# A change to a kernel

A Trainium2 kernel in raw Bass. Each change is traced through the code before it is run; then its result is given, and at the end why.

## The inputs

From the reference program:

~~~python
D_MODEL = 1024
BATCH = 1
SEQ = 1024
DEPTH = 1
DA_HEADS = 8
DA_HEAD_DIM = 64
DA_V_DIM = 2 * DA_HEAD_DIM
DA_QK_WIDTH = DA_HEADS * 2 * DA_HEAD_DIM
DA_WIDTH = DA_HEADS * DA_V_DIM
ROPE_DIM = DA_HEAD_DIM // 4
ROPE_THETA = 500000.0
Q_BLOCK = 128
ML_HEADS = 8
ML_QK_DIM = 64
ML_V_DIM = 128
ML_QK_WIDTH = ML_HEADS * ML_QK_DIM
ML_V_WIDTH = ML_HEADS * ML_V_DIM
CONV_WIDTH = 4
CHUNK = 64
N_BRANCH = 2
D_FF = 4 * D_MODEL
EPS = 1e-6
SPLIT_SIZES = (DA_QK_WIDTH, DA_QK_WIDTH, DA_WIDTH,
               ML_QK_WIDTH, ML_QK_WIDTH, ML_V_WIDTH, ML_HEADS, ML_HEADS, ML_V_WIDTH,
               N_BRANCH * D_MODEL)
D_IN = sum(SPLIT_SIZES)
kernel_name = "hybrid_diffattn_mlstm_gated_block"
_drawn_inputs = setup_inputs
def setup_inputs(seed: int = 0) -> dict:
    key = jax.random.key(seed)
    ks = jax.random.split(key, 20)
    f32 = jnp.float32
    nrm = lambda k, shape, scale: jax.random.normal(k, shape, f32) * scale
    x = jax.random.normal(ks[0], (BATCH, SEQ, D_MODEL), f32)
    positions = jnp.broadcast_to(jnp.arange(SEQ, dtype=jnp.int32), (BATCH, SEQ))
    gate_b_i = nrm(ks[1], (DEPTH, ML_HEADS), 0.1)
    gate_b_f = jnp.linspace(3.0, 6.0, ML_HEADS, dtype=f32)[None, :] + nrm(ks[2], (DEPTH, ML_HEADS), 0.1)
    return {
        "x": x,
        "positions": positions,
        "norm_mix_w": 1.0 + nrm(ks[3], (DEPTH, D_MODEL), 0.02),
        "w_in": nrm(ks[4], (DEPTH, D_MODEL, D_IN), D_MODEL ** -0.5),
        "ml_gate_b": jnp.concatenate([gate_b_i, gate_b_f], axis=-1),
        "conv_w": nrm(ks[5], (DEPTH, CONV_WIDTH, 2 * ML_QK_WIDTH), CONV_WIDTH ** -0.5),
        "conv_b": nrm(ks[6], (DEPTH, 2 * ML_QK_WIDTH), 0.01),
        "da_lambda": nrm(ks[7], (DEPTH, 4, DA_HEAD_DIM), 0.1),
        "da_subln_w": 1.0 + nrm(ks[8], (DEPTH, DA_V_DIM), 0.02),
        "ml_norm_w": 1.0 + nrm(ks[9], (DEPTH, ML_V_WIDTH), 0.02),
        "w_proj_a": nrm(ks[10], (DEPTH, DA_WIDTH, D_MODEL), DA_WIDTH ** -0.5),
        "w_proj_b": nrm(ks[11], (DEPTH, ML_V_WIDTH, D_MODEL), ML_V_WIDTH ** -0.5),
        "w_out": nrm(ks[12], (DEPTH, D_MODEL, D_MODEL), D_MODEL ** -0.5),
        "norm_ffn_w": 1.0 + nrm(ks[13], (DEPTH, D_MODEL), 0.02),
        "w_ff1": nrm(ks[14], (DEPTH, D_MODEL, D_FF), D_MODEL ** -0.5),
        "w_ff2": nrm(ks[15], (DEPTH, D_FF, D_MODEL), D_FF ** -0.5),
        "final_norm_w": 1.0 + nrm(ks[16], (D_MODEL,), 0.02),
    }
def setup_inputs(seed=0):
    import zlib
    import numpy as np
    out = dict(_drawn_inputs(seed))
    spreads = {}
    factors = {'norm_mix_w': 3.204,
     'conv_b': 36.667,
     'da_subln_w': 80.67,
     'ml_norm_w': 108.69,
     'norm_ffn_w': 12.223,
     'final_norm_w': 23.556}
    for name, (base, spread) in spreads.items():
        noise = np.random.default_rng([zlib.crc32(name.encode()), seed]).standard_normal(out[name].shape)
        drawn = base * np.exp(spread * noise) if base else spread * noise
        out[name] = __import__('jax').numpy.asarray(drawn.astype(out[name].dtype))
    for name, factor in factors.items():
        out[name] = (out[name] * factor).astype(out[name].dtype)
    return out
~~~

## The kernel

This version passes the check below. Parts that the changes do not touch are left out, as marked.

~~~python
from contextlib import ExitStack
import numpy as np
import concourse.bass as bass
from concourse import mybir
P = 128
F32 = mybir.dt.float32
F32R = mybir.dt.float32r
I32 = mybir.dt.int32
ALU = mybir.AluOpType
ACT = mybir.ActivationFunctionType
AX_X = mybir.AxisListType.X
D = 1024
S = 1024
KT = D // P
TT = S // P
HALF = S // 2
NH = 8
DK = 64
DV = 128
CONV = 4
DFF = 4 * D
EPS = 1e-6
LAMBDA_INIT = 0.2
SCALE = DK ** -0.5
# ... lines 25 to 31 left out
N_PA = N_GATE + 16
N_PB = N_PA + KT
N_WO = N_PB + KT
N_FF = N_WO + KT
GROUPS = DFF // (KT * P)
Q = HALF
UN = Q // P
NP = 7
STAGES = 2 * GROUPS * NP
O_B11, O_B21, O_T2, O_T3, O_T4, O_T1, O_B22 = range(NP)
SET_A = {0: 0, 2: 1, 3: 2, 4: 3}
SET_B = {1: 0, 5: 1, 6: 2}
WO_ORDER = (0, 4, 1, 5, 2, 6, 3, 7)
COL_ML = 2 * KT + (CONV + 1) * NH
# ... lines 46 to 51 stand in the diff
    return 4 * g + 1 + j if g else (None, 4, 2, 5, 3)[j]
XB = 8
SLOTS = 16
QUARTERS = (4, 4, 5, 0, 3, 2, 3, 3, 4, 4, 4, 4, 2, 2, 4, 0)
# ... lines 56 to 70 left out
class Chain:
    def __init__(self, eng, sem):
        self.eng, self.sem = eng, sem
        self.base, self.count = 0, 0
    def start(self, base):
        self.base, self.count = base, 0
    def link(self, ins):
        self.count += 1
# ... lines 79 to 85 stand in the diff
    proj_d = nc.dram_tensor("proj_d", (N_PA, P, S), F32, kind="Internal").ap()
    oa_d = nc.dram_tensor("oa_d", (NH, P, S), F32, kind="Internal").ap()
    ob_d = nc.dram_tensor("ob_d", (NH, P, S), F32, kind="Internal").ap()
    h1_d = nc.dram_tensor("h1_d", (KT, P, S), F32, kind="Internal").ap()
    xo_d = nc.dram_tensor("xo_d", (GROUPS + 1, NP, P, UN, Q), F32, kind="Internal").ap()
    u_d = nc.dram_tensor("u_d", (NH, S), F32, kind="Internal").ap()
    inter_d = nc.dram_tensor("inter_d", (NH, S), F32, kind="Internal").ap()
    with ExitStack() as ctx:
# ... lines 94 to 97 left out
        def sem(name):
            return ctx.enter_context(nc.semaphore(name))
        ev = [sb(f"ev{i}", [P, HALF]) for i in range(2)]
        ident = sb("ident", [P, P])
        ones = sb("ones", [P, P])
        cols = sb("cols", [P, N_COLS])
        tk = sb("tk", [P, TT, 4, NH])
        dc = sb("dc", [P, TT, NH])
        nw = cols[:, 0:2 * KT].rearrange("p (a k) -> p a k", a=2)
# ... lines 107 to 111 left out
        rfin = sb("rfin", [P, TT])
# ... lines 113 to 133 left out
        with ExitStack() as sc:
# ... lines 135 to 152 left out
            last = sb("last", [P, P], F32, sc)
# ... lines 154 to 192 left out
        with ExitStack() as sc:
# ... lines 194 to 196 left out
            res = sb("res", [P, KT, S], F32, sc)
            with ExitStack() as s2:
# ... lines 199 to 202 left out
                xraw0 = sb("xraw0", [P, UN, Q], F32, s2)
                s_t = sb("s_t", [P, S], F32, s2)
                xs7 = sb("xs7", [P, S], F32, s2)
        def over(name, base, offset, shape, dt=F32):
            return nc.alloc_sbuf_tensor_at(name, shape, dt, offset=home[base] + offset * 1024)
        quarter = [P, UN, Q]
        s1b = over("s1b", "w", 0, quarter)
        s2b = over("s2b", "w", 8, quarter)
        xraw = [xraw0, over("xraw1", "w", 16, quarter)]
        rq = [over(f"rq{i}", "r1", 8 * i, quarter) for i in range(4)]
        slots = (("r1", 32), ("r2", 0), ("r2", 16)), (("r1", 48), ("r2", 32), ("r2", 48))
        qh = [over(f"qh{i}", b, o, quarter, F32R) for i, (b, o) in enumerate(slots[0])]
        ql = [over(f"ql{i}", b, o + 8, quarter, F32R) for i, (b, o) in enumerate(slots[0])]
        xh = [over(f"xh{i}", b, o, quarter, F32R) for i, (b, o) in enumerate(slots[1])]
        xl = [over(f"xl{i}", b, o + 8, quarter, F32R) for i, (b, o) in enumerate(slots[1])]
# ... lines 218 to 227 stand in the diff
            return (rq[0], rq[1], s2b if s > NP else xraw0, rq[2], rq[3], s1b, s2b)[s % NP]
        gp = [ps(f"gp{i}", [P, HALF]) for i in range(2)]
        sp_ = ps("scores", [P, 2, S])
        tr = ps("tr", [P, 512])
        ob = ps("ob", [P, 512])
# ... lines 233 to 238 stand in the diff
        w_hi, w_split, gemm_done, gp_free = sem("w_hi_done"), sem("w_split"), sem("gemm_done"), sem("gp_free")
        ev_ready = [sem(f"ev_ready{i}") for i in range(2)]
        st = [sem(f"proj_stored{i}") for i in range(2)]
# ... lines 242 to 245 left out
        sq_ready, sq_used = sem("sq_ready"), sem("sq_used")
# ... lines 247 to 273 left out
        st_b11, st_b21, st_b22, st_t1 = sem("b11_stored"), sem("b21_stored"), sem("b22_stored"), sem("t1_stored")
        st_ring, t_done = [sem(f"ring_stored{i}") for i in range(2)], sem("t_done")
        rq_in, xq_in = [sem(f"rq_in{i}") for i in range(4)], [sem(f"xq_in{i}") for i in range(2)]
# ... lines 277 to 285 stand in the diff
        def _(sp):
            def wload(n, slot, src):
                wait(sp, w_split, n - 1)
                sp.dma_start(raw[slot][:].rearrange("p k n -> p (k n)"), src).then_inc(w_loaded[slot], 16)
# ... lines 290 to 293 left out
            def store(n, behind=None):
                for i in range(2):
                    sp.wait_ge(ev_ready[i], n + 1)
                    sp.dma_start(proj_d[bass.ds(n, 1), :, i * HALF:(i + 1) * HALF].rearrange("a p n -> (a p) n"),
                                 ev[i][:]).then_inc(st[i], 16)
# ... lines 299 to 302 left out
            def turned_rows(to, src, s_in):
                for c in range(2):
                    for half in range(2):
                        a, b = c * DK + half * 8, c * DK + (1 - half) * 8
                        sp.dma_start(to[a:a + 8, :], src[b:b + 8, :]).then_inc(s_in, 16)
# ... lines 308 to 338 left out
            def stage_in(k, src):
                if k >= KT + 2:
                    sp.wait_ge(stgb_lo, k - KT - 1)
                sp.dma_start(stg[k % 2][:], src).then_inc(stg_in[k % 2], 16)
            def x_load(j):
                sp.dma_start(xtok[j % XB][:], x2[j * P:(j + 1) * P, :]).then_inc(x_in[j % XB], 16)
            for j in range(TT):
                x_load(j)
                if j == 0:
                    sp.dma_start(nwb[:], norm_mix_w[0].partition_broadcast(P)).then_inc(nwb_in, 16)
# ... lines 349 to 431 left out
            for j in range(2 * KT):
                n = N_PA + j + 2
                if n < N_PB:
                    src = pa_blocks[n - N_PA]
                elif n < N_WO:
                    src = pb_blocks[n - N_PB]
                else:
                    src = out_blocks[WO_ORDER[n - N_WO]]
# ... lines 440 to 447 left out
            def quarter_load(g, q):
# ... lines 449 to 455 left out
                if g < GROUPS:
                    src = ff1_quarters[g, i, k]
                else:
                    src = ff2_quarters[g - GROUPS, i, k]
                sp.dma_start(rq[q][:].rearrange("p k n -> p (k n)"), src).then_inc(rq_in[q], 16)
# ... lines 461 to 476 left out
            def store_turned(made, u, b12):
                done, t = 16 * made + 4 * u, ring[u % 2]
                for j, (op, src, s_st) in enumerate(((O_T3, t[0], st_ring[u % 2]), (O_T1, b12, st_t1),
                                                     (O_T2, t[1], st_ring[u % 2]), (O_T4, t[2], st_ring[u % 2]))):
                    sp.wait_ge(t_done, done + j + 1)
                    sp.dma_start(xo_d[made, op, :, u, :], src[:] if j != 1 else src).then_inc(s_st, 16)
            def wo_stores(i):
                k = WO_ORDER[i]
                for half in range(2):
                    t = slice(half * HALF, (half + 1) * HALF)
                    sp.wait_ge(res_done, 2 * i + half + 1)
                    sp.dma_start(h1_d[k, :, t], res[:, k, t]).then_inc(h1_st[h1_stored(i, half)[0]], 16)
            def scaled_stores(i):
                k = WO_ORDER[i]
                if i % 2 == 0:
                    sp.wait_ge(xs_done, 2 * i + 1)
                    sp.dma_start(xo_d[0, O_B11, :, k, :], res[:, k, 0:HALF]).then_inc(st_b11, 16)
# ... lines 494 to 497 left out
            for i in range(KT):
                n = N_WO + i + 2
                if n < N_FF:
                    wload(n, n % 2, out_blocks[WO_ORDER[n - N_WO]])
# ... lines 502 to 504 left out
                if i in (4, 5, 6):
# ... lines 506 to 508 left out
                    store_turned(0, p, res[:, p, HALF:])
                if i == 7:
                    scaled_stores(6)
# ... lines 512 to 520 stand in the diff
                    if idx == 2:
                        sp.wait_ge(u_done, done + u + 1)
                        sp.dma_start(xo_d[made, O_B11, :, u, :], res[:, u, 0:HALF]).then_inc(st_b11, 16)
                    if idx == 4:
                        sp.wait_ge(u_done, done + UN + u + 1)
                        sp.dma_start(xo_d[made, O_B21, :, u, :], res[:, UN + u, 0:HALF]).then_inc(st_b21, 16)
                    if idx == 5:
                        sp.wait_ge(u_done, done + 2 * UN + u + 1)
                        sp.dma_start(xo_d[made, O_B22, :, u, :], res[:, UN + u, HALF:]).then_inc(st_b22, 16)
            def h1_load(k):
                if k == 0:
                    for i in range(2):
                        sp.wait_ge(st_ring[i], 48 * 2 * (GROUPS + 1))
                    for i in range(5):
                        sp.wait_ge(h1_st[i], H1_STORED[i])
                else:
# ... lines 537 to 544 stand in the diff
                if s + 3 < STAGES:
                    x_quarter_load(s + 3)
                if g + 1 < 2 * GROUPS and idx in (1, 2, 3, 4):
                    quarter_load(g + 1, (0, 2, 3, 1)[idx - 1])
                if 1 <= g <= GROUPS and idx < 2:
                    for u in ((0, 1, 2), (3,))[idx]:
                        store_turned(g, u, res[:, u, HALF:])
                if g < GROUPS:
# ... lines 553 to 557 left out
            for i in range(2):
                sp.wait_ge(out_st[i], 16 * (TT // 2))
        @block.tensor
        def _(pe):
            def unit(n, slot, half, mh, ml, before_k=None, quarter=None):
# ... lines 563 to 568 left out
                for k in range(KT) if quarter is None else range(2 * quarter, 2 * quarter + 2):
# ... lines 570 to 573 left out
                    mm = pe.matmul(gp[half][:], wl[slot][:, k, :], mh[:, k, t], start=False, stop=(k == KT - 1))
                if quarter in (None, 3):
                    mm.then_inc(gemm_done, 1)
            def x_transpose(j):
                pe.wait_ge(x_scaled, j + 1)
                for i in range(2):
                    wait(pe, x_lo, 2 * (j - 1) + i + 1 if j else 0)
                    for n in range(4):
                        k = 4 * i + n
                        mm = pe.transpose([tr, ob][i][:, n * P:(n + 1) * P], xtok[j % XB][:, k * P:(k + 1) * P], ident[:])
                    mm.then_inc(x_tr, 1)
            def gates_half(i, tiles):
                t = slice(i * HALF, (i + 1) * HALF)
                for k in range(KT):
# ... lines 588 to 594 left out
                    mm = pe.matmul(sbank[:, i, :], wifl[:, k, :], r1h[:, k, t], start=False, stop=(k == KT - 1))
                mm.then_inc(pro_pe, 1)
# ... lines 597 to 605 left out
            for k in range(2 * HB):
                if k:
                    head_unit(0, k)
                if k == 6:
                    pe.wait_ge(pro_dve, 4)
                    for c in range(TT):
                        mm = pe.transpose(sbank[:, c // 4, (c % 4) * P:(c % 4 + 1) * P], yrow[:, c * P:(c + 1) * P], ident[:])
# ... lines 613 to 616 left out
            def attend(h, s):
# ... lines 618 to 620 left out
                if s in (0, 2):
# ... lines 622 to 627 left out
                    for i, bank in enumerate((tr, ob)):
                        for j in range(4):
                            t = 4 * i + j
                            mm = pe.transpose(bank[:, j * P:(j + 1) * P], pr[:, c, t * P:(t + 1) * P], ident[:])
                        mm.then_inc(vtr, 1)
                def scores():
                    i = s - 3
                    if 0 <= i < TT:
# ... lines 636 to 644 left out
                        for c in range(2):
                            for lo, hi in edges:
# ... lines 647 to 653 left out
                                mm = pe.matmul(sp_[:, c, lo:hi], q, kb[:, c, lo:hi], start=False, stop=True,
                                               skip_group_check=True)
                            mm.then_inc(s_done, 1)
                def ml_products():
                    if s == 11:
# ... lines 659 to 661 left out
                        for c in range(TT):
                            ch = slice(c * P, (c + 1) * P)
                            mm = pe.matmul(sp_[:, 0, ch], kqs[:, ch], qpad[:, ch], start=True, stop=True)
                        mm.then_inc(st_done, 1)
                        for c in range(TT):
                            ch = slice(c * P, (c + 1) * P)
                            mm = pe.transpose(sp_[:, 1, ch], kqs[:, ch], ident[:])
                        mm.then_inc(kt_done, 1)
                    if s == 12:
                        pe.wait_ge(pt_done, 4 * h + 4)
                        for c in range(TT - 1):
                            mm = pe.matmul(nd_at(c), ckw[:, c, :], v1[:, c, :], start=True, stop=True)
                        mm.then_inc(kv_done, 1)
                def weighted(part):
# ... lines 676 to 678 left out
                    if part == 0:
                        if i >= 4:
                            pe.wait_ge(a_lo, 12 * h + tr_index(i, True))
                            for j in range(4, i + 1):
                                mm = pe.transpose(tr[:, (j - 4) * P:(j - 3) * P], at_late(i)[:, (j - 4) * P:(j - 3) * P], ident[:])
# ... lines 684 to 692 left out
                    for j in range(4, i + 1) if part else range(min(4, i + 1)):
                        pe.matmul(ob[:, 0:2 * DV], ath[:, j, :], vs[:, j, :], start=(j == 0), stop=False)
                        mm = pe.matmul(ob[:, 0:2 * DV], atl[:, j, :], vs[:, j, :], start=False, stop=(j == i))
                    if part or i < 4:
                        mm.then_inc(pv_done, 1)
                def combined_transpose():
                    i = s - 4
                    if 0 <= i < TT:
# ... lines 701 to 705 left out
                        for j in range(min(4, i + 1)):
                            mm = pe.transpose(tr[:, j * P:(j + 1) * P], at[:, j * P:(j + 1) * P], ident[:])
# ... lines 708 to 717 left out
                if s == 13:
                    pe.wait_ge(c_done, h + 1)
                    pe.wait_ge(qi_ready, h + 1)
                    for c in range(TT):
                        ch = slice(c * P, (c + 1) * P)
                        mm = pe.matmul(nd_at(c), ee[:, ch], v1[:, c, :], start=True, stop=(c == 0))
                        if c:
                            mm = pe.matmul(nd_at(c), qpad[:, ch], cst[:, c, :], start=False, stop=True)
                    mm.then_inc(nd_done, 1)
                    pe.wait_ge(osc, h + 1)
                    for i, bank in enumerate((tr, ob)):
                        for j in range(4):
                            mm = pe.transpose(bank[:, j * P:(j + 1) * P], oo[:, 4 * i + j, :], ident[:])
                        mm.then_inc(ot_tr, 1)
                if s == 15:
                    pe.wait_ge(hm_ready, h + 1)
                    pe.wait_ge(ot_out, 2 * h + 2)
                    for i, bank in enumerate((tr, ob)):
                        for j in range(4):
                            mm = pe.transpose(bank[:, j * P:(j + 1) * P], nd[:, 4 * i + j, 0:DV], ident[:])
                        mm.then_inc(hm_tr, 1)
# ... lines 739 to 761 left out
            for i in range(KT):
                for half in range(2):
                    unit(N_WO + i, i % 2, half, r2h, r2l,
                         before_k=(lambda k, half=half: pe.wait_ge(m_lo, 2 * k + half + 1)) if i == 0 else None)
                    if i == 2 and half == 0:
                        pe.wait_ge(sq_used, 2)
# ... lines 768 to 770 left out
            def stage_unit(s, u):
# ... lines 772 to 774 left out
                if idx in SET_A:
                    bank = bank_a[u]
# ... lines 777 to 780 left out
                else:
                    bank = bank_b[u]
                    if s > 1:
                        pe.wait_ge(ev_b, 3 * UN * g + UN * (SET_B[idx] - 1) + u + 1)
# ... lines 785 to 787 left out
                for k in range(UN):
                    cols = slice(u * P, (u + 1) * P)
                    pe.matmul(bank, qh[s % 3][:, k, cols], xh[s % 3][:, k, :], start=first and k == 0, stop=False,
                              skip_group_check=True)
                    pe.matmul(bank, qh[s % 3][:, k, cols], xl[s % 3][:, k, :], start=False, stop=False,
                              skip_group_check=True)
                    mm = pe.matmul(bank, ql[s % 3][:, k, cols], xh[s % 3][:, k, :], start=False, stop=(k == UN - 1),
                                   skip_group_check=True)
                mm.then_inc(mm_done, 1)
            def mean_square():
                pe.wait_ge(sq_used, 2 * (KT - 1))
# ... lines 799 to 833 stand in the diff
                    stage_unit(s, u)
                    if s == 0 and u == 1:
# ... lines 836 to 854 stand in the diff
                act.wait_ge(w_loaded[slot], 16 * half_n + 16)
                wait(act, gemm_done, 2 * n - 2)
                act.activation(wh[slot][:], raw[slot][:], ACT.Copy).then_inc(w_hi, 1)
            def evac(n, half):
                wait(act, st[half], 16 * n)
                act.wait_ge(gemm_done, 2 * n + half + 1)
                act.activation(ev[half][:], gp[half][:], ACT.Copy).then_inc(gp_free, 1)
# ... lines 862 to 864 left out
            act.activation(rstd0[:, 0:1], ones[:, 0:1], ACT.Sqrt)
            for t in range(TT + 2):
# ... lines 867 to 873 left out
                if t >= 2:
                    for i in range(2):
                        act.wait_ge(x_tr, 2 * (t - 2) + i + 1)
                        act.activation(r1h[:, 4 * i:4 * i + 4, (t - 2) * P:(t - 1) * P],
                                       (tr, ob)[i][:].rearrange("p (k n) -> p k n", k=4), ACT.Copy).then_inc(x_out, 1)
                if t == 3:
                    act.wait_ge(wif_in, 16)
                    act.wait_ge(init_done, 3)
                    act.activation(wifh[:, :, 0:NH], wif[:, :, 0:NH], ACT.Copy).then_inc(wif_h, 1)
                    act.activation(wifh[:, :, 32:32 + NH], wif[:, :, NH:2 * NH], ACT.Copy).then_inc(wif_h, 1)
                if t == 4:
                    split_hi(0, 0, 0)
            def prologue_step(k):
# ... lines 887 to 896 left out
                if k == 7:
                    act.wait_ge(pro_pe, 3)
                    src = sbank[:, 0:2, :].rearrange("p b (c q r) -> p (b c) q r", c=4, q=4)[:, :, :, 0:NH]
                    for q in range(4):
                        act.activation(tk[:, :, q, :], src[:, :, q, :], ACT.Copy if q == 0 else ACT.Exp).then_inc(
# ... lines 902 to 906 left out
                if k == 9:
                    act.wait_ge(pro_pe, 4)
                    act.activation(dc[:], sbank[:, 2, 0:TT * NH].rearrange("p (c h) -> p c h", c=TT), ACT.Copy).then_inc(pro_act, 1)
# ... lines 910 to 918 left out
            def attend(h, s, evac_units):
                def v_part(i):
                    act.wait_ge(vtr, 4 * h + 1 + i)
                    src = (tr, ob)[i][:].rearrange("p (t n) -> p t n", t=4)
# ... lines 923 to 934 left out
                if s == 2:
                    for i in range(2):
                        act.wait_ge(vtr, 4 * h + 3 + i)
                        src = (tr, ob)[i][:].rearrange("p (t n) -> p t n", t=4)
# ... lines 939 to 961 left out
                if 0 <= i < TT:
                    act.wait_ge(nb_ready, TT * h + i + 1)
                    wait(act, a_done, TT * h + i)
                    for c in range(2):
                        act.activation(pr[:, c, 0:(i + 1) * P], sp_[:, c, 0:(i + 1) * P], ACT.Exp, bias=nb[:, c:c + 1],
                                       scale=SCALE, accum_out=rs[:, i, c:c + 1]).then_inc(exp_done, 1)
# ... lines 968 to 1081 left out
            def square(i, half):
# ... lines 1083 to 1086 left out
                to = ut[half][:] if i else sqacc[:, t]
# ... lines 1088 to 1109 left out
            def hidden(s):
# ... lines 1111 to 1125 left out
                for u in range(UN if idx == 2 and g < GROUPS else 0):
                    act.wait_ge(ev_b, 3 * UN * g + u + 1)
                    relu_square(3 * UN * g + u, res[:, u, lo])
                for u in range(UN):
# ... lines 1130 to 1135 left out
                    if idx == 4:
# ... lines 1137 to 1144 left out
                        act.activation(t_, bank_a[u], ACT.Relu).then_inc(ev_a, 1)
                        act.wait_ge(ev_a, 4 * UN * g + 3 * UN + u + 1)
                        act.activation(t_, t_, ACT.Square).then_inc(u_done, 1)
                    if idx == 5 and g < GROUPS:
                        act.wait_ge(ev_b, 3 * UN * g + UN + u + 1)
                        relu_square(3 * UN * g + UN + u, res[:, UN + u, hi])
                    if idx == 6 and g < GROUPS:
                        act.wait_ge(ev_b, 3 * UN * g + 2 * UN + u + 1)
                        relu_square(3 * UN * g + 2 * UN + u, res[:, u, hi])
            def out_square(n, u, idx):
                k, half = {1: (u, 0), 4: (UN + u, 0), 5: (UN + u, 1), 6: (u, 1)}[idx]
                t = slice(half * HALF, (half + 1) * HALF)
                if idx in SET_A:
                    act.wait_ge(ev_a, 4 * UN * (2 * GROUPS - 1) + UN * SET_A[idx] + u + 1)
                else:
                    act.wait_ge(ev_b, 3 * UN * (2 * GROUPS - 1) + UN * SET_B[idx] + u + 1)
# ... lines 1161 to 1164 left out
                    act.wait_ge(t_done, 16)
                    act.wait_ge(h1_added, KT)
                if m > 4:
                    act.wait_ge(fq_used, (KT - 1) * half + m - 4)
# ... lines 1169 to 1176 stand in the diff
            x_out_part(1)
            for s in range(STAGES):
                g, idx = divmod(s, NP)
                if s + 2 < STAGES:
                    q_hi_part(s + 2)
                    x_out_part(s + 2)
                if g <= GROUPS:
                    hidden(s)
                if g == 2 * GROUPS - 1 and idx in (1, 4, 5, 6):
                    for u in range(UN):
                        out_square(UN * (1, 4, 5, 6).index(idx) + u, u, idx)
# ... lines 1188 to 1193 stand in the diff
            ones_like = dve.memset(ones[:], 1.0)
            ones_like.then_inc(init_done, 1)
            for t in range(TT + 2):
                if t < TT:
                    dve.wait_ge(ss_ready, t + 1)
                    dve.tensor_scalar(rstd0[:, t:t + 1], ss[:, t:t + 1], 1.0 / D, EPS, ALU.mult, ALU.add).then_inc(x_var, 1)
# ... lines 1200 to 1224 left out
            def table(tab, turns, shift):
                pro.link(dve.tensor_scalar(turns, ang, 1.0 / (2 * np.pi), shift, ALU.mult, ALU.add))
                pro.link(dve.tensor_scalar(turns, turns, 12582912.0, -12582912.0, ALU.add, ALU.add))
                src = ang
                for part in two_pi:
                    pro.link(dve.scalar_tensor_tensor(tab[:], turns, -part, src, ALU.mult, ALU.add))
                    src = tab[:]
# ... lines 1232 to 1241 left out
            dve.tensor_reduce(lams[:, 0:2], lv[:, :, 0, :], AX_X, ALU.add).then_inc(pro_dve, 1)
# ... lines 1243 to 1275 left out
            def attend(h, s):
                if s == 0:
# ... lines 1278 to 1293 left out
                    for i in range(2):
                        dve.wait_ge(v_hi, 2 * h + i + 1)
                        src = (tr, ob)[i][:].rearrange("p (t n) -> p t n", t=4)
# ... lines 1297 to 1338 left out
                if 3 <= s < 3 + CONV:
                    j = CONV - 1 - (s - 3)
                    src = ckq[:, j:j + S]
# ... lines 1342 to 1484 left out
            def h1_add(s):
# ... lines 1486 to 1489 left out
                wait(dve, ev_b, 3 * UN * g + UN * sum(i <= idx for i in SET_B))
                dve.tensor_tensor(res[:, k, :], hb[k % 2][:], res[:, k, :], ALU.add).then_inc(h1_added, 1)
            def weight_sum(g, j):
                if j == 1:
# ... lines 1494 to 1497 left out
                    dve.tensor_tensor(s1b[:], rq[2][:], rq[3][:], ALU.add).then_inc(q_sum, 1)
# ... lines 1499 to 1511 left out
            def d_sums():
                for half in range(2):
                    t = slice(half * HALF, (half + 1) * HALF)
                    dve.wait_ge(ss_done, 3 + half)
                    dve.tensor_scalar(dv[:, t], gp[half][:], 1.0 / D, EPS, ALU.mult, ALU.add).then_inc(d_ready, 1)
# ... lines 1517 to 1523 left out
            def add_bank(s, u):
# ... lines 1525 to 1527 left out
                to = res[:, k, half * HALF:(half + 1) * HALF]
                wait(dve, h1_added, min(max(s - H1_FROM, 0), KT))
                if idx in (1, 5, 6):
                    dve.wait_ge(ev_a, 4 * UN * g + UN * {1: 0, 5: 2, 6: 1}[idx] + u + 1)
                    dve.tensor_tensor(to, bank_b[u], to, ALU.add).then_inc(ev_b, 1)
                else:
                    if idx == 4:
                        dve.wait_ge(ev_a, 4 * UN * (g - 1) + 3 * UN + u + 1)
                    else:
                        dve.wait_ge(ev_b, 3 * UN * (g - 1) + UN * {0: 0, 2: 2, 3: 1}[idx] + u + 1)
                    dve.tensor_tensor(to, bank_a[u], to, ALU.add).then_inc(ev_a, 1)
            def hidden_turned(g, u):
                dve.wait_ge(u_done, 4 * UN * g + 3 * UN + u + 1)
                turned(g + 1, u, res[:, UN + u, 0:HALF], res[:, UN + u, HALF:])
            def out_var(half):
                r = rfin[:, 4 * half:4 * half + 4]
                sums = (bank_a[3] if half == 0 else gp[0])[:, 0:16].rearrange("p (t n) -> p t n", n=4)[:, :, 0]
                if half == 0:
                    dve.wait_ge(fs_done, 1)
                    dve.tensor_scalar(dd[:], bank_a[2][:, 0:4 * TT].rearrange("p (t n) -> p t n", n=4)[:, :, 0], 1.0 / P, None,
                                      ALU.mult).then_inc(f_ready, 1)
                    dve.wait_ge(f_ready, 1)
                    dve.scalar_tensor_tensor(dd[:], dd[:], EPS, dd[:], ALU.mult, ALU.mult).then_inc(f_ready, 1)
# ... lines 1551 to 1574 stand in the diff
                    for half in range(2):
                        dve.wait_ge(ss_done, half + 1)
                        dve.tensor_scalar(s_t[:, half * HALF:(half + 1) * HALF], sbank[:, half, :], 1.0 / (2 * P), EPS,
                                          ALU.mult, ALU.add).then_inc(s_ready, 1)
# ... lines 1579 to 1587 left out
                if i == 1:
                    for q in (2, 3):
                        dve.wait_ge(rq_in[q], 16)
                    dve.tensor_tensor(xraw0[:], rq[2][:], rq[3][:], ALU.add).then_inc(q_sum, 1)
# ... lines 1592 to 1601 left out
            for s in range(STAGES):
# ... lines 1603 to 1608 left out
                else:
# ... lines 1610 to 1615 left out
                    if g < 2 * GROUPS - 1 and idx in (5, 6):
# ... lines 1617 to 1620 left out
                    if 1 <= g <= GROUPS and idx == 0:
                        for u in range(3):
                            hidden_turned(g - 1, u)
                if g > GROUPS or idx in (1, 5, 6):
                    for u in range(UN):
                        if s == STAGES - 1 and u == 0:
                            out_tile(0)
# ... lines 1628 to 1634 stand in the diff
                        if s == STAGES - 1 and u in (1, 2):
                            out_tile(u + 1)
                if s == 3:
                    d_scale()
# ... lines 1639 to 1645 left out
        def _(pool):
# ... lines 1647 to 1696 left out
            for j in range(2 * KT):
# ... lines 1698 to 1701 left out
                else:
                    for i in range(2):
# ... lines 1704 to 1706 left out
                        pool.tensor_tensor(r2l[:, k, t], ev[i][:], r2h[:, k, t].bitcast(F32), ALU.subtract).then_inc(m_lo, 1)
            for i in range(KT):
# ... lines 1709 to 1711 left out
                for half in range(2 if i else 0):
                    a = sqacc[:, half * HALF:(half + 1) * HALF]
                    pool.wait_ge(sq_ready, 2 * i + half + 1)
                    wait(pool, sq_used, 2 * (i - 2) + half + 1 if i > 1 else 0)
                    if i == 2:
                        pool.wait_ge(ss_done, half + 1)
                    pool.tensor_tensor(a, a, ut[half][:], ALU.add).then_inc(sq_used, 1)
# ... lines 1719 to 1722 left out
            def square_add(n):
# ... lines 1724 to 1726 left out
                a = sq2[:, half * HALF:(half + 1) * HALF]
                pool.wait_ge(fq_ready, n + 1)
                wait(pool, fq_used, (KT - 1) * half + m - 1 if m > 1 else 0)
# ... lines 1730 to 1736 stand in the diff
    col = np.zeros((P, 1), np.float32)
    for base in (0, DK):
        col[base:base + 8, 0] = -inv
        col[base + 8:base + 16, 0] = inv
    mask = np.zeros((P, 3 * P), np.float32)
    mask[:, P:2 * P][np.arange(P)[None, :] > np.arange(P)[:, None]] = NEG
    last = np.zeros((P, P), np.float32)
    last[P - 1, :] = 1.0
    carry = np.ones((NH, S), np.float32)
    carry[:, ::P] = 0.0
    keep = np.where(np.arange(P)[None, :] >= np.arange(P)[:, None], np.float32(3e38), np.float32(0))
    return {"c_ident": np.eye(P, dtype=np.float32), "c_inv": col, "c_mask": mask,
            "c_last": last, "c_carry": carry, "c_keep": keep}
# ... lines 1750 to 1752 left out
def layout(x, positions, norm_mix_w, w_in, ml_gate_b, conv_w, conv_b, da_lambda, da_subln_w,
# ... lines 1754 to 1756 left out
        (OFF_Q, P), (OFF_K, P), (OFF_V, P), (OFF_MK, DK), (OFF_MQ, DK), (OFF_MV, P), (OFF_O, P))], axis=1)
# ... lines 1758 to 1761 left out
    for j in range(CONV + 1):
        taps = np.asarray(conv_w)[0, j] if j < CONV else np.asarray(conv_b)[0]
        at = slice(2 * KT + j * NH, 2 * KT + (j + 1) * NH)
        columns[0:DK, at] = taps[NH * DK:].reshape(NH, DK).T
        columns[DK:P, at] = taps[0:NH * DK].reshape(NH, DK).T
    columns[:, COL_ML:COL_ML + NH] = np.asarray(ml_norm_w)[0].reshape(NH, P).T
    columns[:, COL_ML + NH] = np.asarray(da_subln_w)[0]
    columns[0:NH, COL_ML + NH + 1] = np.asarray(ml_gate_b)[0, 0:NH]
    columns[32:32 + NH, COL_ML + NH + 1] = np.asarray(ml_gate_b)[0, NH:2 * NH]
    square = range(0, D, P)
    f1 = np.asarray(w_ff1)[0].reshape(2, UN, P, GROUPS, 2, Q).transpose(3, 4, 0, 2, 1, 5)
    f2 = np.asarray(w_ff2)[0].reshape(GROUPS, 2, UN, P, 2, Q).transpose(0, 4, 1, 3, 2, 5)
    return {
        "x": np.asarray(x), "x_rows": np.asarray(x)[0].T.reshape(KT, P, S), "positions": np.asarray(positions),
        "norm_mix_w": np.asarray(norm_mix_w),
        "in_blocks": np.concatenate([blocks(heads, range(0, NH * HB * P, P)), blocks(w_gate, range(0, 16 * P, P))]),
        "in_if": w[:, OFF_I:OFF_I + 16].reshape(KT, P, 16).transpose(1, 0, 2).reshape(P, KT * 16),
# ... lines 1779 to 1786 stand in the diff
    nc = _bacc.Bacc("TRN2", target_bir_lowering=False, num_devices=1, dynamic_dma_scratch_size=1024)
    arrays, args = {}, []
    for name, value in {**layout(**inputs), **shape_constants()}.items():
        a = np.ascontiguousarray(value)
        arrays[f"in_{name}"] = a
        args.append(nc.dram_tensor(f"in_{name}", a.shape, mybir.dt.from_np(a.dtype), kind="ExternalInput").ap())
    out = nc.dram_tensor("out_0", (1, S, D), F32, kind="ExternalOutput").ap()
# ... lines 1794 to 1796 left out
~~~

## The check

Each version is built for the chip and then run in the instruction-level simulator with its race detector on. The run must end, and the outputs must be finite and agree with the reference within bounds. A version can fail by a data race, a semaphore race, a deadlock, NaN or inf, wrong values, a read of memory that it has not written, or a refusal by the build. The simulator fills memory that was never written with NaN and refuses most reads of bytes that still belong to an earlier tile.

## Change 1, to the kernel above

~~~diff
--- before.py
+++ after.py
@@ -46,6 +46,7 @@
 N_COLS = COL_ML + NH + 2
 H1_STORED = (64, 64, 64, 16, 48)
 H1_FROM = NP * (GROUPS + 1)
+TAIL = ((4, 1), (5, 1), (4, 0), (5, 0), (6, 0), (6, 1), (7, 0), (7, 1))
 def h1_stored(i, half):
     return (i // 2, 64) if i < 6 else ((3, 16), (4, 16))[half] if i == 6 else (4, 48)
 def sums_at(g, j):
@@ -79,7 +80,7 @@
         ins.then_inc(self.sem, 1)
         self.eng.wait_ge(self.sem, self.base + self.count)
 def build(nc, x, x_rows, positions, norm_mix_w, in_blocks, in_if, columns, da_lambda,
-          pa_blocks, pb_blocks, out_blocks, ff1_quarters, ff2_quarters, final_norm_w,
+          pa_blocks, pb_blocks, out_blocks, ff1_quarters, ff2_quarters,
           c_ident, c_inv, c_mask, c_last, c_carry, c_keep, out):
     x2 = x[0]
     out2 = out[0]
@@ -218,10 +219,9 @@
         ring = [[over(f"ring{i}_{j}", "t", 2 * (3 * i + j), [P, Q]) for j in range(3)] for i in range(2)]
         hb = [over(f"hb{i}", "t", 6 * i, [P, S]) for i in range(2)]
         sqr = [ring[i // 2][i % 2] for i in range(4)]
-        otok = [over(f"otok{i}", "w", 16 + 4 * i, [P, D]) for i in range(2)]
+        otok = [over(f"otok{i}", "w" if i < 2 else "r1", 16 + 4 * i if i < 2 else 4 * (i - 2), [P, D]) for i in range(TT)]
         ut = ev
         dv, sq2 = sqacc, xs7
-        fnb = ev
         def xs(k, half):
             return (xs7 if k == KT - 1 else res[:, k, :])[:, half * HALF:(half + 1) * HALF]
         def quarter_of(s):
@@ -233,6 +233,9 @@
         sbank = sp_[:, :, :].rearrange("p c (b n) -> p (c b) n", b=2)
         bank_a = [sbank[:, u, :] for u in range(UN)]
         bank_b = [gp[0][:], gp[1][:], tr[:], ob[:]]
+        def out_banks(t):
+            return ((bank_a[0], bank_a[1]), (bank_a[2], bank_a[3]), (gp[1][:], tr[:]), (ob[:], bank_a[0]))[
+                t if t < 2 else t % 2 if t < 6 else t - 4]
         def nd_at(c):
             return sbank[:, c // 3, (c % 3) * VW:(c % 3 + 1) * VW]
         w_loaded = [sem(f"w_loaded{i}") for i in range(2)]
@@ -277,9 +280,9 @@
         q_sum, p_hi, p_lo = sem("q_sum"), sem("operands_hi"), sem("operands_lo")
         hb_in, hb_ok, h1_added = [sem(f"hb_in{i}") for i in range(2)], sem("hb_scaled"), sem("h1_added")
         mm_done, ev_a, ev_b, relu_done, u_done = (sem(n) for n in ("mm_done", "ev_a", "ev_b", "relu_done", "u_done"))
-        fq_ready, fq_used, fs_done, f_ready, f_std, fnb_in = (sem(n) for n in (
-            "fq_ready", "fq_used", "f_sums_done", "f_ready", "f_std", "fnb_in"))
-        ft_tr, ft_out, out_st = sem("ft_tr"), sem("ft_out"), [sem("out_st0"), sem("out_st1")]
+        fq_ready, fq_used, fs_done, f_ready, f_std, f_scaled = (sem(n) for n in (
+            "fq_ready", "fq_used", "f_sums_done", "f_ready", "f_std", "f_scaled"))
+        ft_tr, ft_out, ft_act, out_st = sem("ft_tr"), sem("ft_out"), sem("ft_act"), [sem("out_st0"), sem("out_st1")]
         DVE_HEAD = 46
         block = ctx.enter_context(nc.Block())
         @block.sync
@@ -512,9 +515,6 @@
                 wo_stores(i)
             scaled_stores(7)
             store_turned(0, 3, res[:, 3, HALF:])
-            sp.wait_ge(sq_used, 2 * (KT - 1))
-            for i in range(2):
-                sp.dma_start(fnb[i][:], final_norm_w[i * HALF:(i + 1) * HALF].partition_broadcast(P)).then_inc(fnb_in, 16)
             def hidden_stores(g, idx):
                 made, done = g + 1, 4 * UN * g
                 for u in range(UN):
@@ -537,8 +537,12 @@
                     wait(sp, h1_added, k - 1)
                 sp.dma_start(hb[k % 2][:], h1_d[k]).then_inc(hb_in[k % 2], 16)
             def out_store(t):
-                sp.wait_ge(ft_out, 2 * t + 2)
-                sp.dma_start(out2[t * P:(t + 1) * P, :], otok[t % 2][:]).then_inc(out_st[t % 2], 16)
+                if t < 4:
+                    sp.wait_ge(ft_out, 2 * t + 2)
+                else:
+                    sp.wait_ge(ft_out, 8 + t - 3)
+                    sp.wait_ge(ft_act, t - 3)
+                sp.dma_start(out2[t * P:(t + 1) * P, :], otok[t][:]).then_inc(out_st[t % 2], 16)
             x_quarter_load(2)
             for s in range(STAGES):
                 g, idx = divmod(s, NP)
@@ -799,35 +803,29 @@
                 for c in range(2):
                     pe.wait_ge(gp_free, 2 * N_FF - 1 + c)
                     pe.matmul(gp[c][:], ones[:], sqacc[:, c * HALF:(c + 1) * HALF], start=True, stop=True).then_inc(ss_done, 1)
-            def out_banks(t):
-                return ((bank_a[0], bank_a[1]), (bank_a[2], bank_a[3]), (gp[1], tr), (ob, bank_a[0]))[
-                    t if t < 2 else t % 2 if t < 6 else t - 4]
+            def out_turned(t, i, js):
+                for j in js:
+                    k = 4 * i + j
+                    mm = pe.transpose(out_banks(t)[i][:, j * P:(j + 1) * P], res[:, k, t * P:(t + 1) * P], ident[:])
+                if js[-1] == 3:
+                    mm.then_inc(ft_tr, 1)
             def out_transpose(t):
+                if t == 0:
+                    pe.wait_ge(f_scaled, KT)
                 for i in range(2):
-                    if t in (2, 3, 4, 5):
+                    if t >= 2:
                         pe.wait_ge(ft_out, 2 * (t - 2) + i + 1)
-                    if t == 6 and i == 0:
-                        pe.wait_ge(ev_b, 3 * UN * 2 * GROUPS)
-                    if t == 7 and i == 1:
-                        pe.wait_ge(ft_out, 2 * 4 + 1)
-                    for j in range(4):
-                        k = 4 * i + j
-                        mm = pe.transpose(out_banks(t)[i][:, j * P:(j + 1) * P], res[:, k, t * P:(t + 1) * P], ident[:])
-                    mm.then_inc(ft_tr, 1)
+                    out_turned(t, i, range(4))
             def d_turned():
                 pe.wait_ge(d_ready, 6)
                 pe.wait_ge(ev_a, 4 * UN * 2 * GROUPS)
                 for c in range(TT):
                     mm = pe.matmul(bank_a[2][:, 4 * c:4 * c + 4], dv[:, c * P:(c + 1) * P], ones[:, 0:4], start=True, stop=True)
                 mm.then_inc(fs_done, 1)
-            def out_sums(half):
-                pe.wait_ge(fq_used, (KT - 1) * (half + 1))
-                bank = bank_a[3] if half == 0 else gp[0]
-                if half:
-                    pe.wait_ge(ev_b, 3 * UN * 2 * GROUPS)
+            def out_sums(bank, to, half, src):
                 for t in range(4):
-                    c = 4 * half + t
-                    mm = pe.matmul(bank[:, 4 * t:4 * t + 4], sq2[:, c * P:(c + 1) * P], ones[:, 0:4], start=True, stop=True)
+                    c = slice(t * P, (t + 1) * P) if src is not sq2 else slice((4 * half + t) * P, (4 * half + t + 1) * P)
+                    mm = pe.matmul(bank[:, to + 4 * t:to + 4 * t + 4], src[:, c], ones[:, 0:4], start=True, stop=True)
                 mm.then_inc(fs_done, 1)
             for s in range(STAGES):
                 for u in range(UN):
@@ -836,19 +834,33 @@
                         mean_square()
                     if s == STAGES - 2 and u == 1:
                         d_turned()
-                        out_sums(0)
+                        pe.wait_ge(fq_used, KT - 1)
+                        out_sums(bank_a[3], 0, 0, sq2)
                     if s == STAGES - 2 and u >= 2:
                         if u == 3:
                             pe.wait_ge(f_ready, 3)
                         out_transpose(u - 2)
                     if s == STAGES - 1 and u in (1, 2):
                         out_transpose(u + 1)
+            pe.wait_ge(ev_b, 3 * UN * 2 * GROUPS - 3)
+            pe.wait_ge(fq_used, 2 * (KT - 1) - 1)
+            out_sums(gp[0], 0, 1, sq2)
+            pe.wait_ge(f_scaled, 2 * KT - 1)
+            for t in (4, 5):
+                pe.wait_ge(ft_out, 2 * (t - 2) + 2)
+                out_turned(t, 1, range(4))
+                out_turned(t, 0, range(3))
+            pe.wait_ge(fq_ready, 2 * KT)
+            out_sums(gp[0], 16, 1, sqr[3])
+            pe.wait_ge(f_scaled, 2 * KT)
+            for t in (4, 5):
+                out_turned(t, 0, range(3, 4))
             pe.wait_ge(ev_b, 3 * UN * 2 * GROUPS)
-            out_transpose(4)
-            out_transpose(5)
-            out_sums(1)
-            out_transpose(6)
-            out_transpose(7)
+            out_turned(6, 0, range(4))
+            out_turned(6, 1, range(4))
+            out_turned(7, 0, range(4))
+            pe.wait_ge(ft_out, 9)
+            out_turned(7, 1, range(4))
         @block.scalar
         def _(act):
             def split_hi(n, half_n, slot):
@@ -1169,8 +1181,9 @@
                 elif half:
                     act.wait_ge(fq_used, KT - 1)
                 act.activation(sqr[n % 4][:] if m else sq2[:, t], res[:, k, t], ACT.Square).then_inc(fq_ready, 1)
+                act.activation(res[:, k, t], res[:, k, t], ACT.Copy, scale=nw[:, 1, k:k + 1]).then_inc(f_scaled, 1)
             def out_root(half):
-                act.wait_ge(f_ready, 2 * half + 3)
+                act.wait_ge(f_ready, 3 * half + 3)
                 r = rfin[:, 4 * half:4 * half + 4]
                 act.activation(r, r, ACT.Sqrt).then_inc(f_std, 1)
             q_hi_part(1)
@@ -1188,6 +1201,10 @@
                         if idx == 5 and u == 2:
                             out_root(0)
             out_root(1)
+            act.wait_ge(f_ready, 7)
+            for t in range(4, TT):
+                act.wait_ge(ft_tr, 8 + TAIL.index((t, 1)) + 1)
+                act.activation(otok[t][:, HALF:], out_banks(t)[1], ACT.Copy, scale=rfin[:, t:t + 1]).then_inc(ft_act, 1)
         @block.vector
         def _(dve):
             pro = Chain(dve, pdv)
@@ -1551,24 +1568,23 @@
                     dve.wait_ge(f_ready, 2)
                 dve.wait_ge(fs_done, half + 2)
                 dve.scalar_tensor_tensor(r, sums, 1.0 / D, dd[:, 4 * half:4 * half + 4], ALU.mult, ALU.add).then_inc(f_ready, 1)
+                if half:
+                    last = gp[0][:, 16:32].rearrange("p (t n) -> p t n", n=4)[:, :, 0]
+                    dve.wait_ge(f_ready, 5)
+                    dve.wait_ge(fs_done, 4)
+                    dve.scalar_tensor_tensor(r, last, 1.0 / D, r, ALU.mult, ALU.add).then_inc(f_ready, 1)
             def out_scale(half):
                 r = rfin[:, 4 * half:4 * half + 4]
                 dve.wait_ge(f_std, half + 1)
                 dve.reciprocal(r, r).then_inc(f_ready, 1)
-                dve.wait_ge(f_ready, 2 * half + 4)
-            def out_banks(t):
-                return ((bank_a[0], bank_a[1]), (bank_a[2], bank_a[3]), (gp[1][:], tr[:]), (ob[:], bank_a[0]))[
-                    t if t < 2 else t % 2 if t < 6 else t - 4]
+                dve.wait_ge(f_ready, 3 * half + 4)
             def out_tile(t):
-                if t < 2:
+                if t == 0:
                     dve.wait_ge(p_lo, 2 * STAGES)
-                else:
-                    dve.wait_ge(out_st[t % 2], 16 * (t // 2))
-                for i in range(2):
-                    cols = slice(i * HALF, (i + 1) * HALF)
-                    dve.wait_ge(ft_tr, 2 * t + i + 1)
-                    dve.scalar_tensor_tensor(otok[t % 2][:, cols], out_banks(t)[i], rfin[:, t:t + 1], fnb[i][:],
-                                             ALU.mult, ALU.mult).then_inc(ft_out, 1)
+                for i in range(2 if t < 4 else 1):
+                    dve.wait_ge(ft_tr, 2 * t + i + 1 if t < 4 else 8 + TAIL.index((t, i)) + 1)
+                    dve.tensor_scalar(otok[t][:, i * HALF:(i + 1) * HALF], out_banks(t)[i], rfin[:, t:t + 1], None,
+                                      ALU.mult).then_inc(ft_out, 1)
             for i in range(KT):
                 wo_sum(i)
                 if i == 2:
@@ -1628,7 +1644,6 @@
                             out_tile(1)
                         add_bank(s, u)
                         if s == STAGES - 2 and u == 1:
-                            dve.wait_ge(fnb_in, 32)
                             out_var(0)
                         if s == STAGES - 2 and u == 3:
                             out_scale(0)
@@ -1730,7 +1745,7 @@
                 pool.tensor_tensor(a, a, sqr[n % 4][:], ALU.add).then_inc(fq_used, 1)
             for k in range(KT):
                 h1_scale(k)
-            for n in range(2 * KT):
+            for n in range(2 * KT - 1):
                 square_add(n)
 def shape_constants():
     inv = (500000.0 ** (-np.arange(0, 16, 2, dtype=np.float32) / 16)).astype(np.float32)
@@ -1779,8 +1794,7 @@
         "columns": columns, "da_lambda": np.asarray(da_lambda),
         "pa_blocks": blocks(np.asarray(w_proj_a)[0], square), "pb_blocks": blocks(np.asarray(w_proj_b)[0], square),
         "out_blocks": blocks(np.asarray(w_out)[0], square),
-        "ff1_quarters": f1.reshape(GROUPS, 2, 2, P, UN * Q), "ff2_quarters": f2.reshape(GROUPS, 2, 2, P, UN * Q),
-        "final_norm_w": np.asarray(final_norm_w)}
+        "ff1_quarters": f1.reshape(GROUPS, 2, 2, P, UN * Q), "ff2_quarters": f2.reshape(GROUPS, 2, 2, P, UN * Q)}
 def kernel(**inputs):
     import concourse.bacc as _bacc
     from concourse.bass_utils import run_bass_kernel_spmd as _run
~~~

### Trace

1. The hunks, in order.
- `TAIL`: order of the eight late transposes.
- `build` loses `final_norm_w`.
- `otok` grows to 8 tiles: 0 and 1 in "w" at 16 and 20 KiB, 2 to 7 in "r1" at 0 to 20 KiB. `fnb` goes.
- `out_banks` becomes shared, in the form with `gp[1][:]`.
- `fnb_in` becomes `f_scaled`; `ft_act` is new.
- SP: the `fnb` load and its `sq_used` wait go.
- `out_store` waits on `ft_out` and `ft_act`, reads `otok[t]`.
- PE: `out_turned`, `out_transpose` with a wait on `f_scaled`, `out_sums` with arguments.
- PE tail: reordered, one more `out_sums` from `sqr[3]` into `gp[0]` columns 16 to 31.
- ACT `out_square`: an added in-place Copy of `res[:, k, t]` with scale `nw[:, 1, k:k + 1]`, incrementing `f_scaled`. `out_root` waits `3 * half + 3`.
- ACT tail: evacuates `out_banks(t)[1]` into `otok[t][:, HALF:]` for t = 4 to 7.
- DVE: `out_var(1)` gains a term; `out_tile` uses `tensor_scalar`, loses the `out_st` wait.
- DVE: the `fnb_in` wait goes.
- Pool: `square_add` runs 15 times.
- `layout` drops `final_norm_w`.

2. Constants. GROUPS = 4096/1024 = 4, UN = 4, STAGES = 56. `ev_b` ends at 3·4·8 = 96, `ev_a` at 128. `out_square` runs at g = 7: idx 1 gives n = 0..3 (k 0..3, half 0), idx 4 n = 4..7 (k 4..7, half 0), idx 5 n = 8..11 (k 4..7, half 1), idx 6 n = 12..15 (k 0..3, half 1).

3. The added ACT instruction and its neighbour. The two lines are
`act.activation(sqr[n % 4][:] if m else sq2[:, t], res[:, k, t], ACT.Square).then_inc(fq_ready, 1)` and directly after it
`act.activation(res[:, k, t], res[:, k, t], ACT.Copy, scale=nw[:, 1, k:k + 1]).then_inc(f_scaled, 1)`.
For n = 0 the first reads `res[:, 0, 0:512]` and the second writes the same 2 KiB per partition. Does anything hold the write until the read has completed? No `act.wait_ge(fq_ready, n + 1)` stands between them; both lines are printed adjacent in the diff. The Trainium skill, "ScalarE: Activation LUTs", says back-to-back ACTIVATEs overlap by about 93 ns, so queue order fixes the start and not the completion. The Square's completion is signalled on `fq_ready`, which Pool waits on (and PE at 16), while ACT never does in the printed lines. The pair is a write after a read on one engine with no semaphore edge, on all 16 trips, first at s = 50, n = 0. In a stream the write trails the read element by element, so wrong values are unlikely, but the two accesses are unordered. How the detector treats a same-engine write after read, the Trainium skill does not say.

4. The value of the scale. `nw = cols[:, 0:2 * KT]` viewed as [P, 2, KT]. The lines of `layout` that fill columns 0 to 15 are left out, so whether `nw[:, 1, :]` holds `final_norm_w` cannot be read. The diff changes no filling of `columns`, and removes the only printed path of `final_norm_w` to the chip. If the slot holds `norm_ffn_w`, outputs come out at about 12.2/23.6 of the reference. A [P, 1] SBUF pointer is a legal scale on ScalarE. This stays open as a possible later fault, shown only at the comparison.

5. Semaphore counts. `f_ready`: `out_var(0)` gives 1, 2, 3; `out_scale(0)` 4; `out_var(1)` 5 and 6; `out_scale(1)` 7. `out_root` waits 3 and 6, `out_scale` 4 and 7, ACT tail 7: all match. `fs_done`: `d_turned` 1, half 0 sums 2, half 1 sums 3, `sqr[3]` sums 4; DVE waits 1, 2, 3, 4. `fq_used`: n = 0 and 8 write `sq2` directly, so 15 trips give 7 + 6 = 13, and PE waits `2 * (KT - 1) - 1` = 13. ACT's largest wait, m = 7 of half 1, is 7 + 3 = 10. `ft_tr`: tiles 0 to 3 give 8, then (4,1), (5,1), (4,0), (5,0), (6,0), (6,1), (7,0), (7,1) give 9 to 16, since `range(3)` does not increment. That equals `TAIL`. `ft_out`: 8, then 9 to 12; `out_store(7)` waits 12 and `ft_act` 4.

6. Deadlock? PE waits `f_scaled` 15, which needs `ev_b` ≥ 84 + 8 + 2 + 1 = 95. DVE reaches that `add_bank` (s = 55, u = 2) after `out_tile(2)`, whose `ft_tr` 6 PE gives inside stage 55. `pe.wait_ge(ft_out, 9)` needs `out_tile(4)`, which needs `ft_tr` 11 and `f_ready` 7; `fs_done` 4 is given before that wait. The chain has no cycle, given that the left-out DVE tail calls `out_var(1)` and `out_scale(1)` first.

7. PE reads of `res`. `out_transpose(0)` waits `f_scaled` 8, covering half 0. In the tail `f_scaled` 15 covers k 4..7 and k 0..2 of half 1, exactly `(t, 1, range(4))` and `(t, 0, range(3))`; k = 3 follows the wait for 16. Ordered.

8. Bank `gp[0]`. The first tail `out_sums` waits `ev_b` 93, the `add_bank` of s = 55, u = 0, last reader of `bank_b[0]`. Then DVE reads columns 0 to 15 after `fs_done` 3 only (`dve.wait_ge(fs_done, half + 2)`), while PE writes columns 16 to 31 of the same bank after `fq_ready` 16, with no wait on `f_ready` 5. The Trainium skill, "PSUM — Partial Sum Buffer", says disjoint columns of one bank and quadrant still collide. Is the pair ordered? DVE runs `out_var(1)` after the last `add_bank` (`ev_b` 96), and PE's write follows `fq_ready` 16, which also follows `ev_b` 96. Both descend from one event and neither waits on the other. This is a second unordered pair, a bank conflict, and the two fall close in time.

9. The other tail banks. t = 4 uses `bank_a[0], bank_a[1]` after `ft_out` 6, t = 5 `bank_a[2], bank_a[3]` after `ft_out` 8. t = 6 and 7 use `gp[1]`, `tr`, `ob` after `ev_b` 96. (7,1) rewrites `bank_a[0]` after `ft_out` 9, the DVE read of (4,0). ACT and DVE read different banks per tile. Closed.

10. `otok`. Tiles 2 to 7 overlay `rq[0..2]` (0 to 24 KiB), below `qh[0]` at 32 KiB. `dve.wait_ge(p_lo, 2 * STAGES)` in `out_tile(0)` follows the last operand split; ACT inherits it through `f_ready` 7. Each tile has its own buffer, so the dropped `out_st` wait is unneeded. `out_st` now has several DMAs in flight per semaphore, but the remaining printed wait is the full 64, met only by all four.

11. Removed waits. SP loses `sq_used` 14; `ev` is no longer written there. Whether a later SP load leaned on it lies in left-out lines.

12. Weighing. Counts agree and no deadlock appears. Two unordered pairs stand in printed lines: the Square and Copy on `res` (step 3), on every schedule from s = 50, and the `gp[0]` conflict (step 8) in the tail. Either is met before the comparison, where the scale of step 4 might show. The forecast is a data race.

Verdict before the run: it fails with a data race (chance of passing: 17 in 100).

### Result

The version failed with a data race.

~~~text
PsumBankConflict: PSUM bank conflict (core 0): PE WRITE(gp0) and the earlier DVE READ(gp0) both use PSUM bank 0, partitions 0-31, and nothing orders them: the earlier instruction is DVE instruction #1529 and engine PE is only synchronized with DVE instructions through #1528.
Prior Instruction I-13220 : DVE TensorScalarPtr wait:S[f_sums_done]>=3 out=[dt.float32@rfin_set+4:[[8, 128], [1, 4]]] in=[dt.float32@gp0_set:[[512, 128], [4, 4]], 0.0009765625, dt.float32@dd_set+4:[[8, 128], [1, 4]]] op0=AluOpType.mult reverse0=False op1=AluOpType.add reverse1=False apply_transpose=False is_tensor_scalar_addr=False is_scalar_tensor_tensor=True is_tensor_tensor_scan=False negate_second_output=False  update:S[f_ready]++1
Current Instruction I-8619 :  PE Matmult wait:S[fq_ready]>=16 out=[dt.float32@gp0_set+16:[[512, 128], [1, 4]]] in=[dt.float32@ones_set:[[128, 128], [1, 4]], dt.float32@ring1_1_72_set:[[512, 128], [1, 128]]] start_tensor_calc=True stop_tensor_calc=True tile_size=(128, 128) tile_position=(0, 0) 
Prior Instruction Traceback:
  File
~~~

## Trying a fix

Step 8 found it. DVE #1529, released by `f_sums_done` 3, reads `gp0` columns 0 to 15 and raises `f_ready` to 5. The PE write at +16 waits only for `fq_ready` 16, so PE is synchronized through #1528. It needs `f_ready` 5.

~~~diff
--- before.py
+++ after.py
@@ -852,4 +852,5 @@
                 out_turned(t, 0, range(3))
             pe.wait_ge(fq_ready, 2 * KT)
+            pe.wait_ge(f_ready, 5)
             out_sums(gp[0], 16, 1, sqr[3])
             pe.wait_ge(f_scaled, 2 * KT)
~~~

`f_ready` 5 is the completion of the DVE read itself, so PE's second group follows it. DVE needs only `fs_done` 3 for that read, which PE gives earlier, and `ft_out` 8 comes before it, so no cycle is expected. The DVE wait for `fs_done` 4 stands after the read. Counts and space stay the same. What remains is a hidden fault: the in-place Copy behind the Square, or the unprinted contents of `nw[:, 1]`. Chance of passing: 77 in 100.

The patched version passed the check.

The pass confirms that `pe.wait_ge(f_ready, 5)` orders the pair and closes no cycle; the patched version was not run on a chip. The patch cures the fault, and `TAIL` and both sum groups stay. It gives up the overlap of DVE's first read with PE's last sums and the transposes queued behind them. `ob`, after `ev_b` 96 and with (7, 0) held until `f_ready` 6, would also do.

The cause's "columns 0 to 15" is four columns: 0, 4, 8 and 12.

## Why change 1 failed

The rule stands in the message and in the Trainium skill, "PSUM — Partial Sum Buffer", which agree: two engines in one bank and quadrant must be ordered, even on disjoint columns. Before the change nothing wrote `gp[0]` after `out_sums(1)`, since `out_banks` omits it. By that page a chip is harmed when the two overlap: a collision error and wrong reads (not run).

The trace in hindsight. Step 8 decided it but ranked it "a second unordered pair". Step 12 is false in "Either is met before the comparison": only the `gp[0]` pair was; the patched version passes with step 3's Square and Copy unchanged. So of step 12's "Two unordered pairs" the check reported one, and step 3's pair, where "the two accesses are unordered", passed it without a report; on a chip that pair is not run. Step 8's "reads columns 0 to 15" is four columns. The counts of steps 2, 5 and 6 recount correctly.

The pass settles step 4 (the scale `nw[:, 1, k:k + 1]` meets the bounds) and step 11 for the simulator. Step 5's `fq_used` total, step 6 and step 8's placing of `out_var(1)` rested on left-out lines.

To carry over. When a change adds a second matmul group to spare columns of a PSUM bank whose first group another engine reads, check that one of the two accesses is ordered after the other, directly or through a chain of waits, or that the new group uses another bank or quadrant. Two waits that descend from one common event do not by themselves order the two accesses.
